# A change to a kernel

A Trainium2 kernel in raw Bass. Each change is traced through the code before it is run; then its result is given, and at the end why.

## The inputs

From the reference program:

~~~python
D_MODEL = 1024
BATCH = 1
SEQ = 256
DEPTH = 2
CHUNK = 64
Q_BLOCK = 128
HEAD_DIM = 64
ATTN_HEADS = D_MODEL // 128
CONV_GROUPS = D_MODEL // 256
HGRN_HEADS = D_MODEL // 256
CONV_WIDTH = 3
ATTN_W = ATTN_HEADS * HEAD_DIM
CONV_C = CONV_GROUPS * HEAD_DIM
HGRN_W = HGRN_HEADS * HEAD_DIM
D_MIX = ATTN_W + CONV_C + HGRN_W
IN_SIZES = (ATTN_W, ATTN_W, ATTN_W, ATTN_HEADS,
            CONV_C, CONV_C, CONV_C,
            HGRN_W, HGRN_W, HGRN_W, HGRN_W)
D_IN = sum(IN_SIZES)
IN_SPLITS = [int(v) for v in np.cumsum(IN_SIZES)[:-1]]
D_FF = (7 * D_MODEL) // 2
N_EXPERTS = 8
TOP_K = 2
N_DENSE = (DEPTH + 1) // 2
N_MOE = DEPTH // 2
EPS = 1e-6
FORGET_BIAS_MEAN = 3.0
MASK_VALUE = -1e30
MASK_LOG_DECAY = -1e4
TINY = 1e-30
GRID_W = 64
A_HEADS = 8
A_KV_HEADS = 2
A_GROUP = A_HEADS // A_KV_HEADS
A_HEAD_DIM = 64
AXIAL_THETA = 10000.0
B_HEADS = 8
B_QK_DIM = 32
B_V_DIM = 2 * B_QK_DIM
B_ROT_DIM = B_QK_DIM // 4
ROPE_THETA = 500000.0
C_HEADS = 8
C_Q_RANK = 384
def setup_inputs(seed=0):
    out = dict(first_inputs(seed))
    for name, value in second_inputs(seed + 1).items():
        if name != "x":
            out[name + "_2"] = value
    return out
def setup_inputs(seed=0):
    import zlib
    import numpy as np
    out = dict(_drawn_inputs(seed))
    spreads = {}
    factors = {'hgrn_lb_logits': 6.948,
     'moe_router_b': 4.407,
     'ln1_g_2': 6.103,
     'a_q_norm_2': 8.0,
     'a_k_norm_2': 8.0,
     'b_lambda_2': 5.302,
     'b_subln_2': 8.0,
     'c_q_norm_2': 8.0,
     'c_kv_norm_2': 8.0,
     'ln2_g_2': 3.248,
     'final_g_2': 2.739}
    for name, (base, spread) in spreads.items():
        noise = np.random.default_rng([zlib.crc32(name.encode()), seed]).standard_normal(out[name].shape)
        drawn = base * np.exp(spread * noise) if base else spread * noise
        out[name] = __import__('jax').numpy.asarray(drawn.astype(out[name].dtype))
    for name, factor in factors.items():
        out[name] = (out[name] * factor).astype(out[name].dtype)
    return out
~~~

## The kernel

This version passes the check below. Parts that the changes do not touch are left out, as marked.

~~~python
import itertools
from contextlib import ExitStack
import numpy as np
import concourse.bass as bass
from concourse import mybir
F32 = mybir.dt.float32
F32R = mybir.dt.float32r
ACT = mybir.ActivationFunctionType
ALU = mybir.AluOpType
AX = mybir.AxisListType.X
P = 128
S = 256
NT = S // P
# ... lines 14 to 16 left out
HD = 64
NH = 8
SLOT = [0, 2, 1, 3]
UNIT = 2048
UC = UNIT // DK
# ... lines 22 to 28 left out
LEVELS = 8
PB = 4
SUMS = 6
D_FF = 3584
G1 = D_FF // UC
NE = 8
# ... lines 35 to 37 left out
QW = NOPE + ROT
MIX1 = 17
MIX2 = 37
U_FIRST = 2 * MIX1 + 3 * G1
ROUNDS = S // P
GF = 512
GE = D_FF // GF
NG = NE * GE
PER_G = 6
U_MOE = PER_G * NG
U_SECOND = U_FIRST + U_MOE
U_ALL = U_SECOND + 2 * (MIX2 + 2 * G2)
MOE_ORDER = [0, 1, 2, 3]
# ... lines 51 to 65 left out
    def next(self, k=1):
        self.n += k
        return self.n
# ... lines 69 to 71 left out
    def next(self, sem, k=1):
        return self.of.setdefault(sem.name, Count()).next(k)
    def now(self, sem):
        return self.of.setdefault(sem.name, Count()).n
class Heads:
    def __init__(self, pair, value, place, dst, keys=S, bias=None, decay=None, less=None):
        self.pair, self.value, self.place, self.dst = pair, value, place, dst
        self.keys, self.bias, self.decay, self.less = keys, bias, decay, less
class Projection:
    def __init__(self, dst, tokens=False, scale=1.0, func=ACT.Copy, then=None, layer=None, wide=None):
        self.dst, self.tokens, self.scale, self.func = dst, tokens, scale, func
        self.then, self.layer, self.wide = then, layer, wide
def build(nc, io):
    ctx = ExitStack()
    with ctx:
        def sem(name):
            return ctx.enter_context(nc.semaphore(name))
        x_loaded, small_loaded, tables_loaded, stored = (
            sem(n) for n in ("x_loaded", "small_loaded", "tables_loaded", "out_stored"))
# ... lines 91 to 95 left out
        drained = sem("projection_drained")
        flogit_done, flogit_taken, softplus_done, lsf_ready, dcum_done, decay_taken = (
            sem(n) for n in ("flogit_done", "flogit_taken", "softplus_done", "lsf_ready", "dcum_done",
                             "decay_taken"))
        lb_shifted, lb_exped = sem("lb_shifted"), sem("lb_exped")
        hn_squared, hn_summed, hn_rooted, hn_inverse, hn_spread, hn_applied = (
            sem(n) for n in ("hn_squared", "hn_summed", "hn_rooted", "hn_inverse", "hn_spread",
                             "hn_applied"))
# ... lines 104 to 106 left out
        conv_ready, z_sigmoid, f_clipped, f_logged, decays_ready = (
            sem(n) for n in ("conv_ready", "z_sigmoid", "f_clipped", "f_logged", "decays_ready"))
        rk_turned, rk_ready, cum_done, cum_exped, decayed_ready = (
            sem(n) for n in ("rk_turned", "rk_ready", "cum_done", "cum_exped", "decayed_ready"))
        level_done, level_masked, level_added, cross_done, cross_taken, hgrn_done, hgrn_taken = (
            sem(n) for n in ("level_done", "level_masked", "level_added", "cross_done", "cross_taken",
                             "hgrn_done", "hgrn_taken"))
# ... lines 114 to 139 left out
        top = (nc.sbuf_base + 63) // 64 * 64
        def at(name, shape, offset, dtype=F32):
            return nc.alloc_sbuf_tensor_at(name, shape, dtype, offset=offset)
        def rows(shape):
            n = 4
            for x in shape[1:]:
                n *= x
            return (n + 31) // 32 * 32
# ... lines 148 to 150 left out
            def put(self, name, shape, dtype=F32):
                t = at(name, shape, self.top, dtype)
                self.top += rows(shape)
                return t
# ... lines 155 to 160 left out
        hT = base.put("hT", [P, DK, S])
        at_hhi = base.top
        hhi = base.put("hhi", [P, DK, S], F32R)
        at_hlo = base.top
        hlo = base.put("hlo", [P, DK, S], F32R)
# ... lines 166 to 168 left out
        selT = base.put("selT", [16, DK, P])
        ident = base.put("ident", [P, P])
        ones = base.put("ones", [P, P])
        epsc = base.put("epsc", [P, 1])
        rs = base.put("rs", [16, S])
        small = base.put("small", [P, 512])
        rstd = small[:, 0:S]
        qs1 = base.put("qs1", [P, 1])
        selw = base.put("selw", [P, DK, 16])
# ... lines 178 to 180 left out
        PS = ctx.enter_context(nc.psum_tensor("PS", [P, 8, 512], F32))
        def banks(b, n):
            return PS[:, b:b + n, :].rearrange("p b c -> p (b c)")
        def pair(t, i):
            return t[:, 2 * i:2 * i + 2, :].rearrange("p t s -> p (t s)")
        def flat(t):
            return t[:].rearrange("p t s -> p (t s)")
        c1 = Region(arena)
        tri = c1.put("tri", [P, NT, S])
# ... lines 190 to 192 left out
        bsum = c1.put("bsum", [P, NT, LEVELS * P])
        lmask = c1.put("lmask", [P, LEVELS, P])
# ... lines 195 to 197 left out
        yT = c1.put("yT", [P, DK, S])
        rgs = c1.put("rgs", [P, 2, S])
        rw = Region(c1.top)
        cx = rw.put("cx", [P, 2, S])
        cb = rw.put("cb", [P, 2, S])
        cc1 = rw.put("cc1", [P, 2, S])
        cu = rw.put("cu", [P, 2, S + 2])
        rq = rw.put("rq", [P, 2, S])
        zf = rw.put("zf", [P, NT, S])
        ri = rw.put("ri", [P, NT, S])
        rd = Region(rw.top)
        rk = rd.put("rk", [P, 2, S])
        rkt = rd.put("rkt", [P, NT, S])
        lf = rd.put("lf", [P, NT, S])
        lf2 = rd.put("lf2", [P, NT, S])
        cy = rd.put("cy", [P, 2, S])
        ra = Region(rd.top)
        pb1 = [ra.put(f"pb1{i}", [P, 4, S]) for i in range(PB)]
        pt1 = [ra.put(f"pt1{i}", [P, 4, NT, P]) for i in range(2)]
        qkT = ra.put("qkT", [P, 8, S])
        vtok = ra.put("vtok", [P, NT, 512])
        nd = ra.put("nd", [NH, S])
        lsf = ra.put("lsf", [P, NT, NH])
# ... lines 221 to 231 stand in the diff
        rf = Region(c1.top)
        sil = [rf.put(f"sil{i}", [P, 512]) for i in range(2)]
# ... lines 234 to 296 left out
        def vec1(l, name):
            a, b = V1[name]
            return v1[:, l, a:b]
# ... lines 300 to 310 left out
        def fox_heads(l):
            jobs = []
            for t in range(NT):
                for c in range(2):
                    def head(i, c=c):
                        return 4 * c + SLOT[i]
                    def operands(i, t=t, head=head):
                        h = head(i)
                        lo = HD * (h % 2)
                        return (qkT[lo:lo + HD, h // 2, t * P:(t + 1) * P],
                                qkT[lo:lo + HD, 4 + h // 2, 0:(t + 1) * P])
                    jobs.append(Heads(
                        operands, keys=(t + 1) * P,
                        decay=lambda i, t=t, head=head: (onehot[:, head(i), :], nd[:, 0:(t + 1) * P]),
                        bias=lambda i, t=t, head=head: (dq[:, t, head(i):head(i) + 1], cmask[:, t, 0:(t + 1) * P]),
                        value=lambda i, b, head=head: vtok[:, b, head(i) * HD:(head(i) + 1) * HD],
                        place=lambda i: (HD * (SLOT[i] % 2), SLOT[i] // 2),
                        dst=yT[:, 2 * c:2 * c + 2, t * P:(t + 1) * P]))
            return jobs
# ... lines 330 to 346 left out
        def diff_heads():
            jobs = []
            for t in range(NT):
                for c in range(2):
                    for part in range(2):
                        def operands(h, t, part=part):
                            lo = HD * (h % 2) + 32 * part
# ... lines 354 to 358 left out
        def latent_heads():
            return [four_heads(t, c, lambda h, t: (qc[0:QW, h, t * P:(t + 1) * P], kc[0:QW, h, :]),
# ... lines 361 to 369 stand in the diff
            out += [Projection(pair(cc, i)) for i in range(3)]
            return out + [Projection(pair(sg, i), func=ACT.Sigmoid) for i in range(12)]
        def sync_program(sp):
            def load(s):
                if s >= RAW:
                    sp.wait_ge(lo_ready, s - RAW + 1)
                if U_FIRST <= s < U_SECOND:
                    src = io["wm"][MOE_ORDER[s - U_FIRST]]
                else:
                    src = io["ws"][s if s < U_FIRST else s - U_MOE]
                sp.dma_start(raw[s % RAW][:], src).then_inc(raw_landed[s % RAW], 16)
# ... lines 381 to 409 left out
        def scalar_program(act):
# ... lines 411 to 413 left out
            def after(sem, k=1):
                act.wait_ge(sem, C.next(sem, k))
            def step(ins):
                ins.then_inc(act_chain, 1)
                act.wait_ge(act_chain, C.next(act_chain))
# ... lines 419 to 428 left out
            def norm(i, split=True):
# ... lines 430 to 437 left out
                for j in range(DK // 2):
                    C.next(h_scaled)
                    if split:
                        act.wait_ge(h_scaled, C.now(h_scaled))
                        act.activation(hhi[:, 2 * j:2 * j + 2, :], hT[:, 2 * j:2 * j + 2, :], ACT.Copy).then_inc(h_hi, 1)
            def out_of(bank, dst, scale=1.0, func=ACT.Copy, wide=None):
                act.wait_ge(unit_used, take())
                src = PS[:, bank, :] if wide is None else PS[:, bank, :].rearrange("p (t c) -> p t c", t=wide)
                act.activation(dst, src, func, scale=scale).then_inc(drained, 1)
                C.next(drained)
            def fill(n=1):
# ... lines 449 to 462 stand in the diff
                turns = list(itertools.accumulate(j.value is not None for j in jobs))
                k = 0
                for n in range(len(jobs) + 2):
                    if n < len(jobs):
# ... lines 467 to 469 left out
                        if n >= PB:
                            act.wait_ge(turned, turned_before + turns[n - PB + (jobs[n - PB].value is None)])
# ... lines 472 to 477 left out
                    if n >= 2 and jobs[n - 2].value:
                        after(mixed)
                        act.activation(jobs[n - 2].dst, PS[:, 6, 0:2 * P].rearrange("p (t q) -> p t q", t=2),
                                       ACT.Copy).then_inc(mixed_out, 1)
# ... lines 482 to 484 left out
                    if 1 <= n <= len(jobs) and jobs[n - 1].value:
                        kb = jobs[n - 1].keys // P
                        tp = banks(4, 2).rearrange("p (h b q) -> p h b q", h=4, b=NT)
                        after(turned)
                        if k >= 2:
# ... lines 490 to 508 stand in the diff
                z, a, e = (ft[:, i, :].rearrange("p (t h) -> p t h", t=NT) for i in range(3))
                after(flogit_taken)
# ... lines 511 to 534 stand in the diff
                head_norm(yT[:], DK, 16, 1.0 / HD, hT[:])
                for j in range(DK // 2):
                    after(hn_applied)
                    if j == 3:
                        after(y_gated)
# ... lines 540 to 545 stand in the diff
                    take()
                    act.wait_ge(unit_used, used)
                    act.activation(sil[i][:], PS[:, 4 + 2 * i, :], ACT.Silu).then_inc(silu_done, 1)
                    after(act_mult)
                    act.activation(ahi[i][:], sil[i][:].rearrange("p (t s) -> p t s", t=2), ACT.Copy).then_inc(ff_hi, 1)
# ... lines 551 to 666 left out
            def relu_ffn():
                def up(g):
# ... lines 669 to 672 left out
                    act.activation(bhi[i][:], rl[i][:].rearrange("p (t s) -> p t s", t=2), ACT.Copy).then_inc(ff_hi, 1)
# ... lines 674 to 679 left out
            after(x_loaded, 32)
# ... lines 681 to 687 stand in the diff
            norm(2)
            first_mixer(1)
# ... lines 690 to 692 left out
            act.activation(ex, ex, ACT.Exp).then_inc(logits_exped, 1)
            after(rows_done)
            act.activation(rows_hi_T[:].rearrange("p t d -> p (t d)"), banks(0, 4), ACT.Copy).then_inc(rows_hi, 1)
# ... lines 696 to 710 left out
        def vector_program(dve):
# ... lines 712 to 714 left out
            def after(sem, k=1):
                dve.wait_ge(sem, C.next(sem, k))
            def step(ins):
                ins.then_inc(dve_chain, 1)
                dve.wait_ge(dve_chain, C.next(dve_chain))
# ... lines 720 to 743 left out
            def drain():
                take()
                C.next(drained)
            def fill(n=1):
# ... lines 748 to 762 stand in the diff
                    for t in range(t0, min(t0 + 2, nt)):
                        ins = dve.scalar_tensor_tensor(
                            out=dst[:, t, :], in0=dst[:, t, :], scalar=gain(t),
# ... lines 766 to 771 stand in the diff
                wide = lambda x: x[0:n, :].unsqueeze(1).to_broadcast([n, nt, S])
                fill()
                fill()
                after(rope_turned)
                dve.tensor_tensor(tmp, out[0:n, 0:nt, :], wide(sin), ALU.mult).then_inc(rope_taken, 1)
                step(dve.tensor_tensor(buf, buf, wide(cos), ALU.mult))
                after(rope_taken)
                dve.tensor_tensor(buf, buf, tmp, ALU.add).then_inc(rope_done, 1)
# ... lines 780 to 819 left out
            def lower_bounds():
                a, b = lbw[:, 0, :], lbw[:, 1, :]
                m, t = pb1[0][:, 0, :], pb1[0][:, 1, :]
                step(dve.tensor_tensor(m, a, b, ALU.max))
                step(dve.tensor_tensor(a, a, m, ALU.subtract))
                dve.tensor_tensor(b, b, m, ALU.subtract).then_inc(lb_shifted, 1)
                after(lb_exped)
                step(dve.tensor_tensor(t, a, b, ALU.add))
                step(dve.reciprocal(t, t))
                step(dve.tensor_tensor(a, a, t, ALU.mult))
                step(dve.tensor_tensor(b, b, t, ALU.mult))
                step(dve.tensor_tensor(lbl[:, 0, :], a, a, ALU.subtract))
                step(dve.tensor_tensor(t, a, b, ALU.add))
                step(dve.tensor_tensor(lbl[:, 1, :], t, a, ALU.subtract))
                step(dve.tensor_scalar(lbw[:], lbl[:], -1.0, 1.0, ALU.mult, ALU.add))
            def short_conv(l):
                w = vec1(l, "conv").rearrange("p (t j) -> p t j", t=2)
                dve.wait_ge(drained, C.now(drained))
                dve.memset(cu[:, :, 0:2], 0.0)
                step(dve.tensor_tensor(cu[:, :, 2:2 + S], cc1[:], cx[:], ALU.mult))
                for t in range(2):
                    step(dve.tensor_scalar(cy[:, t, :], cu[:, t, 0:S], w[:, t, 0:1], None, ALU.mult))
                    for j in (1, 2):
# ... lines 843 to 849 stand in the diff
                step(dve.tensor_tensor(lf[:], lf[:], om, ALU.mult))
                step(dve.tensor_tensor(lf[:], lf[:], lb, ALU.add))
                dve.tensor_tensor(rkt[:], rkt[:], om, ALU.mult)
# ... lines 853 to 897 stand in the diff
                dve.tensor_tensor(pair(yT, 3), pair(yT, 3), flat(rgs), ALU.mult).then_inc(y_gated, 1)
                for j in range(DK // 2):
                    ts = slice(2 * j, 2 * j + 2)
                    after(y_hi)
# ... lines 902 to 914 stand in the diff
                dve.tensor_tensor(out, out, PS[:, j, :], ALU.add).then_inc(x_added, 1)
# ... lines 916 to 1138 left out
            dve.memset(epsc[:], EPS).then_inc(consts_set, 1)
            after(x_loaded, 32)
# ... lines 1141 to 1147 stand in the diff
            norm(2)
            first_mixer(1)
# ... lines 1150 to 1166 left out
        def tensor_program(pe):
# ... lines 1168 to 1172 left out
            def after(sem, k=1):
                pe.wait_ge(sem, C.next(sem, k))
            def empty(b, n, sem):
                emptied[b:b + n] = [(sem, C.next(sem))] * n
            def claim(b, n=1):
                for sem, value in dict.fromkeys(x for x in emptied[b:b + n] if x):
                    pe.wait_ge(sem, value)
                emptied[b:b + n] = [None] * n
            def mm(out, a, b, start, stop):
                return pe.matmul(out, a, b, start=start, stop=stop, skip_group_check=True)
# ... lines 1183 to 1190 left out
            def arrive(k):
                if k in coming:
                    pe.wait_ge(*coming.pop(k))
# ... lines 1194 to 1198 left out
            def unit_T(bank, hi, lo):
                w_hi, w_lo = take()
                claim(bank)
                wh, wl = by_k(w_hi, DK, UC), by_k(w_lo, DK, UC)
                for f in range(2):
                    for k in range(DK):
                        arrive(k)
                        cs = slice(f * P, (f + 1) * P)
                        ins = mm3(PS[:, bank, f * S:(f + 1) * S], wh[:, k, cs], wl[:, k, cs], hi[:, k, :], lo[:, k, :],
                                  k == 0, k == DK - 1)
                ins.then_inc(unit_used, 1)
            def unit_tok(bank, hi, lo):
                w_hi, w_lo = take()
                claim(bank)
                wh, wl = by_k(w_hi, DK, UC), by_k(w_lo, DK, UC)
                for t in range(NT):
                    for k in range(DK):
                        ts = slice(t * P, (t + 1) * P)
                        ins = mm3(PS[:, bank, t * UC:(t + 1) * UC], hi[:, k, ts], lo[:, k, ts], wh[:, k, :], wl[:, k, :],
                                  k == 0, k == DK - 1)
                ins.then_inc(unit_used, 1)
            def fill(n=1):
                for _ in range(min(n, len(fillers))):
                    f = fillers.pop(0)
                    (unit_tok if f.tokens else unit_T)(7, hhi, hlo)
                    empty(7, 1, drained)
            def norm(i, split=True):
# ... lines 1226 to 1230 left out
                ins.then_inc(summed, 1)
                empty(SUMS, 1, rooted)
# ... lines 1233 to 1247 stand in the diff
                    claim(b)
                    for t in range(t0, min(t0 + 2, nt)):
# ... lines 1250 to 1255 stand in the diff
                    ins = mm(out[0:n, t, :], tables["rot" + which][0:n, 0:n], buf[:, t, :], True, True)
                ins.then_inc(rope_turned, 1)
                empty(0, (nt + 1) // 2, rope_taken)
                fill()
            def attention(jobs, pbs, pts, fill_every=1):
# ... lines 1261 to 1263 left out
                for n in range(len(jobs) + 2):
# ... lines 1265 to 1293 left out
                    if 1 <= n <= len(jobs) and jobs[n - 1].value:
# ... lines 1295 to 1300 left out
                            for b in range(j.keys // P):
                                ins = pe.transpose(tp[:, i, b, :], buf[:, i, b * P:(b + 1) * P], ident[:])
# ... lines 1303 to 1380 stand in the diff
                for h in range(4):
                    lo = HD * (h % 2)
                    for t in range(NT):
                        out = PS[lo:lo + HD, 5, (h // 2) * S + t * P:(h // 2) * S + (t + 1) * P]
                        hs = slice((h % 2 * 2 + h // 2) * P, (h % 2 * 2 + h // 2 + 1) * P)
                        vs = slice(h * HD, (h + 1) * HD)
                        if t:
                            mm(out, ri[:, 0, vs], aX[:, hs], True, False)
# ... lines 1389 to 1394 stand in the diff
            def project_to_x(hi, lo):
                for j in range(DK // 2):
# ... lines 1397 to 1702 left out
    bsum = np.zeros((P, NT, LEVELS, P), f)
    lmask = np.zeros((P, LEVELS, P), f)
# ... lines 1705 to 1742 left out
    selw = np.zeros((P, DK, 16), f)
# ... lines 1744 to 1750 left out
def k_units(w, cols=UC):
    K, N = w.shape
    return w.reshape(K // P, P, N // cols, cols).transpose(2, 1, 0, 3).reshape(N // cols, P, -1)
# ... lines 1754 to 1760 left out
def pack(inp):
    f = np.float32
    units = []
# ... lines 1764 to 1772 stand in the diff
            units += pipelined(a, down_units(inp["ffn_w_down"][0]))
# ... lines 1774 to 1793 left out
    wide = lambda w: w.reshape(NE, 2, 4, P, GE, GF).transpose(0, 4, 1, 3, 2, 5).reshape(NE, GE, 2, P, UNIT)
# ... lines 1795 to 1801 left out
        wf = w_in[l][:, 1536:1544].reshape(DK, P, NH).transpose(1, 0, 2).reshape(P, -1)
        conv = inp["conv_w"][l].reshape(3, 2, P).transpose(2, 1, 0).reshape(P, 6)
# ... lines 1804 to 1821 left out
def kernel(**inputs):
# ... lines 1823 to 1826 left out
    io = {k: nc.dram_tensor(f"in_{k}", a.shape, F32, kind="ExternalInput").ap() for k, a in arrays.items()}
    io["out"] = nc.dram_tensor("out_T", (P, DK, S), F32, kind="ExternalOutput").ap()
# ... lines 1829 to 1832 left out
~~~

## The check

Each version is built for the chip and then run in the instruction-level simulator with its race detector on. The run must end, and the outputs must be finite and agree with the reference within bounds. A version can fail by a data race, a semaphore race, a deadlock, NaN or inf, wrong values, a read of memory that it has not written, or a refusal by the build. The simulator fills memory that was never written with NaN and refuses most reads of bytes that still belong to an earlier tile.

## Change 1, to the kernel above

~~~diff
--- before.py
+++ after.py
@@ -221,11 +221,13 @@
         dq = ra.put("dq", [P, NT, NH])
         ft = ra.put("ft", [P, 3, NT * NH])
         rh = Region(rd.top)
-        qe = [rh.put(f"qe{t}", [P, 2, LEVELS, P]) for t in range(NT)]
-        ke = [rh.put(f"ke{t}", [P, 2, LEVELS, P]) for t in range(NT)]
-        aT = rh.put("aT", [P, NT, 512])
-        aX = hT[:, 2:4, :].rearrange("p t s -> p (t s)")
-        am = hT[:, 0:2, :].rearrange("p t s -> p (t s)")
+        qe = rh.put("qe", [P, 2, LEVELS, P])
+        ke = rh.put("ke", [P, 2, LEVELS, P])
+        kx = rh.put("kx", [P, 2, P])
+        assert rh.top <= rd.top + (PB + 2) * rows([P, 4, S])
+        aT = yT[:, 0:4, :].rearrange("p (t a) s -> p t (a s)", t=NT)
+        aX = cy[:].rearrange("p t s -> p (t s)")
+        am = lf2[:].rearrange("p t s -> p (t s)")
         ry = Region(rw.top)
         yhi = ry.put("yhi", [P, DK, S], F32R)
         ylo = ry.put("ylo", [P, DK, S], F32R)
@@ -361,9 +363,7 @@
                                lambda h, b: vc[:, b, h * HD:(h + 1) * HD], 8)
                     for t in range(NT) for c in range(2)]
         def waiting_projections1(l):
-            return [Projection(flat(zf), tokens=True, then="decays", layer=l), Projection(flat(cx)), Projection(flat(cb)),
-                    Projection(flat(cc1), then="conv", layer=l), Projection(flat(rq), func=ACT.Silu),
-                    Projection(flat(ri), tokens=True), Projection(flat(rgs), func=ACT.Silu)]
+            return [Projection(flat(cc1), then="conv", layer=l), Projection(flat(rgs), func=ACT.Silu)]
         def waiting_projections2():
             out = [Projection(pair(qkb, i), scale=32 ** -0.5 if i < 2 else 1.0) for i in range(4)]
             out += [Projection(vb[:, :, i * UC:(i + 1) * UC], tokens=True, wide=NT) for i in range(2)]
@@ -449,14 +449,16 @@
                 for _ in range(min(n, len(fillers))):
                     f = fillers.pop(0)
                     out_of(7, f.dst, f.scale, f.func, f.wide)
-                    if f.then == "decays":
-                        decays()
+            def head_square(src, sq):
+                act.activation(sq, src, ACT.Square).then_inc(hn_squared, 1)
+            def head_root(bank, rows_, scale):
+                after(hn_summed)
+                act.activation(rs[0:rows_, :], PS[0:rows_, bank, 0:S], ACT.Sqrt, bias=epsc[0:rows_, :],
+                               scale=scale).then_inc(hn_rooted, 1)
             def head_norm(src, nt, rows_, scale, sq):
-                act.activation(sq, src, ACT.Square).then_inc(hn_squared, 1)
+                head_square(src, sq)
                 fill()
-                after(hn_summed)
-                act.activation(rs[0:rows_, :], PS[0:rows_, SUMS, 0:S], ACT.Sqrt, bias=epsc[0:rows_, :],
-                               scale=scale).then_inc(hn_rooted, 1)
+                head_root(SUMS, rows_, scale)
                 fill()
             def attention(jobs, pbs, pts, fill_every=1):
                 turned_before, mixed_before = C.now(turned), C.now(mixed)
@@ -490,19 +492,11 @@
                             act.wait_ge(mixed, mixed_before + k - 1)
                         act.activation(pts[k % 2][:, :, 0:kb, :], tp[:, :, 0:kb, :], ACT.Copy).then_inc(pt_ready, 1)
                         k += 1
-            def decays():
+            def first_mixer(l):
+                out_of(6, flat(zf))
                 act.wait_ge(drained, C.now(drained))
                 act.activation(flat(lf), flat(zf), ACT.Sigmoid).then_inc(z_sigmoid, 1)
                 act.activation(flat(rkt), flat(zf), ACT.Sigmoid, scale=-1.0).then_inc(z_sigmoid, 1)
-                after(f_clipped)
-                act.activation(lf[:], lf[:], ACT.Ln).then_inc(f_logged, 1)
-                act.activation(lf2[:], lf2[:], ACT.Ln).then_inc(f_logged, 1)
-            def first_mixer(l):
-                for i in range(4):
-                    out_of(4 + i % 2, pair(qkT, i))
-                for i in range(2):
-                    out_of(4 + i, vtok[:, :, i * UC:(i + 1) * UC], wide=NT)
-                fillers.extend(waiting_projections1(l))
                 if l == 0:
                     after(lb_shifted)
                     act.activation(lbw[:], lbw[:], ACT.Exp).then_inc(lb_exped, 1)
@@ -511,24 +505,38 @@
                 step(act.activation(a, z, ACT.Abs))
                 step(act.activation(e, a, ACT.Exp, scale=-1.0))
                 act.activation(a, e, ACT.Ln, bias=1.0).then_inc(softplus_done, 1)
+                after(f_clipped)
+                act.activation(lf[:], lf[:], ACT.Ln).then_inc(f_logged, 1)
+                act.activation(lf2[:], lf2[:], ACT.Ln).then_inc(f_logged, 1)
+                out_of(7, flat(rq), func=ACT.Silu)
+                out_of(6, flat(ri))
                 after(dcum_done)
-                act.activation(dq[:], PS[:, 6, 0:NT * NH].rearrange("p (t h) -> p t h", t=NT),
+                act.activation(dq[:], PS[:, 5, 0:NT * NH].rearrange("p (t h) -> p t h", t=NT),
                                ACT.Copy).then_inc(decay_taken, 1)
-                act.activation(nd[:], PS[0:NH, 7, 0:S], ACT.Copy, scale=-1.0).then_inc(decay_taken, 1)
+                act.activation(nd[:], PS[0:NH, 4, 0:S], ACT.Copy, scale=-1.0).then_inc(decay_taken, 1)
+                out_of(7, pair(qkT, 0))
+                after(rk_turned)
+                act.activation(flat(rk), PS[:, 4, :], ACT.Copy).then_inc(rk_ready, 1)
+                cum_exp()
+                out_of(6, pair(qkT, 1))
+                out_of(7, pair(qkT, 2))
+                out_of(6, pair(qkT, 3))
                 act.wait_ge(drained, C.now(drained))
-                head_norm(qkT[:], 8, 16, 1.0 / HD, hT[:])
+                head_square(qkT[:], hT[:])
+                cum_exp()
+                out_of(7, vtok[:, :, 0:UC], wide=NT)
+                head_root(5, 16, 1.0 / HD)
                 C.next(hn_applied, 4)
+                out_of(6, vtok[:, :, UC:2 * UC], wide=NT)
+                out_of(7, flat(cx))
+                after(cross_done)
+                act.activation(aX.rearrange("p (b s) -> p b s", b=2), PS[:, 0:2, 0:2 * P], ACT.Copy).then_inc(cross_taken, 1)
+                out_of(6, flat(cb))
+                after(hgrn_done)
+                act.activation(pair(yT, 3), PS[:, 5, :], ACT.Copy).then_inc(hgrn_taken, 1)
+                fillers.extend(waiting_projections1(l))
                 attention(fox_heads(l), pb1, pt1)
                 fill(len(fillers))
-                after(rk_turned)
-                act.activation(flat(rk), PS[:, 6, :], ACT.Copy).then_inc(rk_ready, 1)
-                for t in range(NT):
-                    after(cum_done)
-                    act.activation(qe[t][:].rearrange("p g l s -> p (g l s)"), banks(4 * t, 4), ACT.Exp).then_inc(cum_exped, 1)
-                after(cross_done)
-                act.activation(aX.rearrange("p (b s) -> p b s", b=2), PS[:, 0:2, 0:2 * P], ACT.Copy).then_inc(cross_taken, 1)
-                after(hgrn_done)
-                act.activation(pair(yT, 3), PS[:, 5, :], ACT.Copy).then_inc(hgrn_taken, 1)
                 after(hgrn_taken)
                 act.wait_ge(mixed_out, C.now(mixed_out))
                 after(conv_ready)
@@ -540,6 +548,9 @@
                     act.activation(yhi[:, 2 * j:2 * j + 2, :], yT[:, 2 * j:2 * j + 2, :], ACT.Copy).then_inc(y_hi, 1)
                 for j in range(DK // 2):
                     take()
+            def cum_exp():
+                after(cum_done)
+                act.activation(qe[:].rearrange("p g l s -> p (g l s)"), banks(0, 4), ACT.Exp).then_inc(cum_exped, 1)
             def swiglu():
                 def up(g):
                     i, used = g % 2, take()
@@ -681,7 +692,6 @@
             split_hi(0)
             split_hi(1)
             norm(0)
-            after(small_loaded, 16 * 12)
             first_mixer(0)
             norm(1)
             swiglu()
@@ -748,15 +758,12 @@
                 for _ in range(min(n, len(fillers))):
                     f = fillers.pop(0)
                     drain()
-                    if f.then == "decays":
-                        decays(f.layer)
                     if f.then == "conv":
                         short_conv(f.layer)
-            def head_norm(dst, nt, rows_, gain, banks4):
-                fill()
+            def head_inverse(rows_):
                 after(hn_rooted)
                 dve.reciprocal(rs[0:rows_, :], rs[0:rows_, :]).then_inc(hn_inverse, 1)
-                fill()
+            def head_apply(dst, nt, gain, banks4):
                 for t0 in range(0, nt, 2):
                     b = banks4[(t0 // 2) % len(banks4)]
                     after(hn_spread)
@@ -766,6 +773,11 @@
                             in1=PS[:, b, (t - t0) * S:(t - t0 + 1) * S], op0=ALU.mult, op1=ALU.mult)
                     ins.then_inc(hn_applied, 1)
                     C.next(hn_applied)
+            def head_norm(dst, nt, rows_, gain, banks4):
+                fill()
+                head_inverse(rows_)
+                fill()
+                head_apply(dst, nt, gain, banks4)
             def rope(buf, nt, n, which, tmp):
                 cos, sin = tables["cos" + which], tables["sin" + which]
                 out = banks(0, (nt + 1) // 2).rearrange("p (t s) -> p t s", s=S)
@@ -843,7 +855,37 @@
                         step(dve.scalar_tensor_tensor(out=cy[:, t, :], in0=cu[:, t, j:j + S], scalar=w[:, t, j:j + 1],
                                                       in1=cy[:, t, :], op0=ALU.mult, op1=ALU.add))
                 dve.tensor_tensor(pair(yT, 2), flat(cb), flat(cy), ALU.mult).then_inc(conv_ready, 1)
-            def decays(l):
+            def levels(t, vs):
+                for v in vs:
+                    b = v % 2 * 2
+                    after(level_done)
+                    mask = lmask[:, v, :].unsqueeze(1).unsqueeze(1).to_broadcast([P, 2, 2, P])
+                    dst = aT[:, t, :] if v == 0 else am
+                    dve.tensor_tensor(dst.rearrange("p (b g s) -> p b g s", b=2, g=2),
+                                      PS[:, b:b + 2, 0:2 * P].rearrange("p b (g s) -> p b g s", g=2), mask,
+                                      ALU.mult).then_inc(level_masked, 1)
+                    after(level_masked)
+                    if v:
+                        dve.tensor_tensor(aT[:, t, :], aT[:, t, :], am[:], ALU.add).then_inc(level_added, 1)
+                        after(level_added)
+            def decayed(t):
+                after(cum_exped)
+                for g in range(2):
+                    over = lambda x: x[:, g, t * P:(t + 1) * P].unsqueeze(1).to_broadcast([P, LEVELS, P])
+                    step(dve.tensor_tensor(ke[:, g], qe[:, g], over(rk), ALU.mult))
+                    ins = dve.tensor_tensor(qe[:, g], qe[:, g], over(rq), ALU.mult)
+                ins.then_inc(decayed_ready, 1)
+                C.next(decayed_ready)
+            def first_mixer(l):
+                drain()
+                z, a, e = (ft[:, i, :].rearrange("p (t h) -> p t h", t=NT) for i in range(3))
+                fb = vec1(l, "fbias").unsqueeze(1).to_broadcast([P, NT, NH])
+                after(flogit_done)
+                dve.tensor_tensor(z, PS[:, 5, 0:NT * NH].rearrange("p (t h) -> p t h", t=NT), fb,
+                                  ALU.add).then_inc(flogit_taken, 1)
+                if l == 0:
+                    after(small_loaded, 16 * 12)
+                    lower_bounds()
                 lb = lbl[:, l, :].unsqueeze(1).to_broadcast([P, NT, S])
                 om = lbw[:, l, :].unsqueeze(1).to_broadcast([P, NT, S])
                 after(z_sigmoid, 2)
@@ -853,45 +895,39 @@
                 step(dve.tensor_scalar(lf2[:], lf[:], TINY, 1.0 / LN_CUT, ALU.max, ALU.mult))
                 dve.tensor_scalar(lf2[:], lf2[:], 1.0, None, ALU.min)
                 dve.tensor_scalar(lf[:], lf[:], LN_CUT, None, ALU.max).then_inc(f_clipped, 1)
-                after(f_logged, 2)
-                dve.tensor_tensor(lf[:], lf[:], lf2[:], ALU.add).then_inc(decays_ready, 1)
-            def first_mixer(l):
-                for i in range(6):
-                    drain()
-                fillers.extend(waiting_projections1(l))
-                step(dve.tensor_scalar(qs1[:], vec1(l, "qg"), HD ** -0.5, None, ALU.mult))
-                if l == 0:
-                    lower_bounds()
-                z, a, e = (ft[:, i, :].rearrange("p (t h) -> p t h", t=NT) for i in range(3))
-                fb = vec1(l, "fbias").unsqueeze(1).to_broadcast([P, NT, NH])
-                after(flogit_done)
-                dve.tensor_tensor(z, PS[:, 6, 0:NT * NH].rearrange("p (t h) -> p t h", t=NT), fb,
-                                  ALU.add).then_inc(flogit_taken, 1)
                 after(softplus_done)
                 dve.scalar_tensor_tensor(out=lsf[:], in0=z, scalar=0.0, in1=a, op0=ALU.min,
                                          op1=ALU.subtract).then_inc(lsf_ready, 1)
-                head_norm(qkT, 8, 16, lambda t: qs1[:] if t < 4 else vec1(l, "kg"), [4, 5])
+                after(f_logged, 2)
+                dve.tensor_tensor(lf[:], lf[:], lf2[:], ALU.add).then_inc(decays_ready, 1)
+                drain()
+                drain()
+                drain()
+                step(dve.tensor_scalar(qs1[:], vec1(l, "qg"), HD ** -0.5, None, ALU.mult))
+                drain()
+                after(rk_ready)
+                decayed(0)
+                levels(0, (0, 1, 2))
+                drain()
+                levels(0, (3, 4, 5))
+                drain()
+                levels(0, (6, 7))
+                dve.wait_ge(decayed_ready, C.now(decayed_ready))
+                step(dve.tensor_copy(kx[:], ke[:, :, LEVELS - 1, :]))
+                drain()
+                decayed(1)
+                levels(1, (0, 1))
+                head_inverse(16)
+                drain()
+                head_apply(qkT, 8, lambda t: qs1[:] if t < 4 else vec1(l, "kg"), [4, 5])
+                levels(1, (2, 3, 4))
+                drain()
+                levels(1, (5, 6, 7))
+                drain()
                 after(decay_taken, 2)
+                fillers.extend(waiting_projections1(l))
                 attention(fox_heads(l), pb1)
                 fill(len(fillers))
-                after(rk_ready)
-                for t in range(NT):
-                    if t == 0:
-                        decayed(0)
-                    for v in range(LEVELS):
-                        b = v % 4 * 2
-                        after(level_done)
-                        mask = lmask[:, v, :].unsqueeze(1).unsqueeze(1).to_broadcast([P, 2, 2, P])
-                        dst = aT[:, t, :] if v == 0 else am
-                        dve.tensor_tensor(dst.rearrange("p (b g s) -> p b g s", b=2, g=2),
-                                          PS[:, b:b + 2, 0:2 * P].rearrange("p b (g s) -> p b g s", g=2), mask,
-                                          ALU.mult).then_inc(level_masked, 1)
-                        after(level_masked)
-                        if v:
-                            dve.tensor_tensor(aT[:, t, :], aT[:, t, :], am[:], ALU.add).then_inc(level_added, 1)
-                            after(level_added)
-                        if t == 0 and v == 1:
-                            decayed(1)
                 g = vec1(l, "mix_gain")
                 head_norm(yT, DK, 16, lambda t: g[:, t:t + 1], [4, 5])
                 dve.wait_ge(hn_applied, C.now(hn_applied))
@@ -902,13 +938,6 @@
                     dve.tensor_tensor(ylo[:, ts, :], yT[:, ts, :], yhi[:, ts, :].bitcast(F32),
                                       ALU.subtract).then_inc(y_split, 1)
                 project_to_x()
-            def decayed(t):
-                after(cum_exped)
-                for g in range(2):
-                    over = lambda x: x[:, g, t * P:(t + 1) * P].unsqueeze(1).to_broadcast([P, LEVELS, P])
-                    step(dve.tensor_tensor(ke[t][:, g], qe[t][:, g], over(rk), ALU.mult))
-                    ins = dve.tensor_tensor(qe[t][:, g], qe[t][:, g], over(rq), ALU.mult)
-                ins.then_inc(decayed_ready, 1)
             def add_to_x(j, used):
                 out = pair(xT, j)
                 dve.wait_ge(unit_used, used)
@@ -1141,7 +1170,6 @@
             split_lo(0)
             split_lo(1)
             norm(0)
-            after(small_loaded, 16 * 12)
             first_mixer(0)
             norm(1)
             swiglu()
@@ -1233,15 +1261,14 @@
                 C.next(h_scaled, 4)
                 if split:
                     split_in_pairs(h_ready)
-            def head_norm(nt, sel_of, selT_of, rows_, sq, banks4):
-                fill()
-                claim(SUMS)
+            def head_sums(nt, sel_of, rows_, sq, bank):
+                claim(bank)
                 after(hn_squared)
                 for t in range(nt):
-                    ins = mm(PS[0:rows_, SUMS, 0:S], sel_of(t), sq[:, t, :], t == 0, t == nt - 1)
+                    ins = mm(PS[0:rows_, bank, 0:S], sel_of(t), sq[:, t, :], t == 0, t == nt - 1)
                 ins.then_inc(hn_summed, 1)
-                empty(SUMS, 1, hn_rooted)
-                fill()
+                empty(bank, 1, hn_rooted)
+            def head_spread(nt, selT_of, rows_, banks4):
                 after(hn_inverse)
                 for t0 in range(0, nt, 2):
                     b = banks4[(t0 // 2) % len(banks4)]
@@ -1250,6 +1277,11 @@
                         ins = mm(PS[:, b, (t - t0) * S:(t - t0 + 1) * S], selT_of(t), rs[0:rows_, :], True, True)
                     ins.then_inc(hn_spread, 1)
                     empty(b, 1, hn_applied)
+            def head_norm(nt, sel_of, selT_of, rows_, sq, banks4):
+                fill()
+                head_sums(nt, sel_of, rows_, sq, SUMS)
+                fill()
+                head_spread(nt, selT_of, rows_, banks4)
             def rope(buf, nt, n, which):
                 out = banks(0, (nt + 1) // 2).rearrange("p (t s) -> p t s", s=S)
                 for t in range(nt):
@@ -1303,78 +1335,70 @@
                         ins.then_inc(turned, 1)
                         turns += 1
                         emptied[4:6] = [(pt_ready, C.now(pt_ready) + turns - weighs)] * 2
-            def first_mixer(l):
-                for i in range(4):
-                    unit_T(4 + i % 2, hhi, hlo)
-                    empty(4 + i % 2, 1, drained)
-                for i in range(2):
-                    unit_tok(4 + i, hhi, hlo)
-                    empty(4 + i, 1, drained)
-                fillers.extend(waiting_projections1(l))
-                if l == 0:
-                    after(small_loaded, 16 * 12)
+            def project(unit, bank):
+                unit(bank, hhi, hlo)
+                empty(bank, 1, drained)
+            def forget_logits(l):
                 wf = vec1(l, "wf").rearrange("p (k h) -> p k h", k=DK)
-                claim(6)
+                claim(5)
                 pe.wait_ge(h_scaled, C.now(h_scaled))
                 for t in range(NT):
                     for k in range(DK):
-                        ins = mm(PS[:, 6, t * NH:(t + 1) * NH], hT[:, k, t * P:(t + 1) * P], wf[:, k, :],
+                        ins = mm(PS[:, 5, t * NH:(t + 1) * NH], hT[:, k, t * P:(t + 1) * P], wf[:, k, :],
                                  k == 0, k == DK - 1)
                 ins.then_inc(flogit_done, 1)
-                empty(6, 1, flogit_taken)
-                claim(6)
-                claim(7)
+                empty(5, 1, flogit_taken)
+            def forget_sums():
+                claim(4, 2)
                 after(lsf_ready)
                 for t in range(NT):
                     for b in range(t + 1):
-                        mm(PS[:, 6, t * NH:(t + 1) * NH], tri[:, b, t * P:(t + 1) * P], lsf[:, b, :], b == 0, b == t)
+                        mm(PS[:, 5, t * NH:(t + 1) * NH], tri[:, b, t * P:(t + 1) * P], lsf[:, b, :], b == 0, b == t)
                 for b in range(NT):
-                    ins = mm(PS[0:NH, 7, 0:S], lsf[:, b, :], tri[:, b, :], b == 0, b == NT - 1)
+                    ins = mm(PS[0:NH, 4, 0:S], lsf[:, b, :], tri[:, b, :], b == 0, b == NT - 1)
                 ins.then_inc(dcum_done, 1)
-                C.next(decay_taken)
-                empty(6, 2, decay_taken)
-                decay_taken_now = C.now(decay_taken)
-                head_norm(8, lambda t: selw[:, t, :], lambda t: selT[:, t, :], 16, hT, [4, 5])
-                pe.wait_ge(decay_taken, decay_taken_now)
-                pe.wait_ge(hn_applied, C.now(hn_applied))
-                attention(fox_heads(l), pb1, pt1)
-                fill(len(fillers))
-                claim(6)
+                empty(5, 1, decay_taken)
+                empty(4, 1, decay_taken)
+            def keys_turned():
+                claim(4)
                 after(decays_ready)
-                kp = PS[:, 6, :].rearrange("p (g s) -> p g s", g=2)
+                kp = PS[:, 4, :].rearrange("p (g s) -> p g s", g=2)
                 for g in range(2):
                     for t in range(NT):
                         ins = pe.transpose(kp[:, g, t * P:(t + 1) * P], rkt[:, t, g * P:(g + 1) * P], ident[:])
                 ins.then_inc(rk_turned, 1)
-                empty(6, 1, rk_ready)
-                for t in range(NT):
-                    claim(4 * t, 4)
-                    for g in range(2):
-                        for c in range(2):
-                            ins = mm(PS[:, 4 * t + 2 * g + c, :], lf[:, t, g * P:(g + 1) * P],
-                                     bsum[:, t, c * 512:(c + 1) * 512], True, True)
-                    ins.then_inc(cum_done, 1)
-                    empty(4 * t, 4, cum_exped)
-                for t in range(NT):
-                    after(decayed_ready)
-                    for v in range(LEVELS):
-                        b = v % 4 * 2
-                        claim(b, 2)
-                        for h in range(4):
-                            lo, g = HD * (h % 2), h // 2
-                            own = v == LEVELS - 1
-                            k_in = rk[lo:lo + HD, g, t * P:(t + 1) * P] if own else ke[t][lo:lo + HD, g, v, :]
-                            q_in = rq[lo:lo + HD, g, t * P:(t + 1) * P] if own else qe[t][lo:lo + HD, g, v, :]
-                            ins = mm(PS[:, b + h % 2, g * P:(g + 1) * P], k_in, q_in, True, True)
-                        ins.then_inc(level_done, 1)
-                        empty(b, 2, level_masked)
+                empty(4, 1, rk_ready)
+            def decay_sums(t):
+                claim(0, 4)
+                for g in range(2):
+                    for c in range(2):
+                        ins = mm(PS[:, 2 * g + c, :], lf[:, t, g * P:(g + 1) * P], bsum[:, t, c * 512:(c + 1) * 512],
+                                 True, True)
+                ins.then_inc(cum_done, 1)
+                empty(0, 4, cum_exped)
+            def levels(t, vs):
+                for v in vs:
+                    if v == 0:
+                        after(decayed_ready)
+                    b = v % 2 * 2
+                    claim(b, 2)
+                    for h in range(4):
+                        lo, g = HD * (h % 2), h // 2
+                        own = v == LEVELS - 1
+                        k_in = rk[lo:lo + HD, g, t * P:(t + 1) * P] if own else ke[lo:lo + HD, g, v, :]
+                        q_in = rq[lo:lo + HD, g, t * P:(t + 1) * P] if own else qe[lo:lo + HD, g, v, :]
+                        ins = mm(PS[:, b + h % 2, g * P:(g + 1) * P], k_in, q_in, True, True)
+                    ins.then_inc(level_done, 1)
+                    empty(b, 2, level_masked)
+            def across():
                 claim(0, 2)
                 for h in range(4):
                     lo, g = HD * (h % 2), h // 2
-                    ins = mm(PS[:, h % 2, g * P:(g + 1) * P], ke[0][lo:lo + HD, g, LEVELS - 1, :],
-                             qe[1][lo:lo + HD, g, LEVELS - 1, :], True, True)
+                    ins = mm(PS[:, h % 2, g * P:(g + 1) * P], kx[lo:lo + HD, g, :], qe[lo:lo + HD, g, LEVELS - 1, :],
+                             True, True)
                 ins.then_inc(cross_done, 1)
                 empty(0, 2, cross_taken)
+            def recurrence_out():
                 claim(5)
                 after(level_added, NT * (LEVELS - 1))
                 pe.wait_ge(cross_taken, C.now(cross_taken))
@@ -1389,6 +1413,40 @@
                         ins = mm(out, ri[:, t, vs], aT[:, t, hs], t == 0, True)
                 ins.then_inc(hgrn_done, 1)
                 empty(5, 1, hgrn_taken)
+            def first_mixer(l):
+                project(unit_tok, 6)
+                forget_logits(l)
+                project(unit_T, 7)
+                project(unit_tok, 6)
+                if l == 0:
+                    after(small_loaded, 16 * 12)
+                forget_sums()
+                project(unit_T, 7)
+                keys_turned()
+                decay_sums(0)
+                project(unit_T, 6)
+                levels(0, (0, 1, 2))
+                project(unit_T, 7)
+                levels(0, (3, 4, 5))
+                project(unit_T, 6)
+                levels(0, (6, 7))
+                decay_sums(1)
+                project(unit_tok, 7)
+                head_sums(8, lambda t: selw[:, t, :], 16, hT, 5)
+                levels(1, (0, 1))
+                project(unit_tok, 6)
+                head_spread(8, lambda t: selT[:, t, :], 16, [4, 5])
+                levels(1, (2, 3, 4))
+                project(unit_T, 7)
+                levels(1, (5, 6, 7))
+                across()
+                project(unit_T, 6)
+                recurrence_out()
+                fillers.extend(waiting_projections1(l))
+                pe.wait_ge(hn_applied, C.now(hn_applied))
+                pe.wait_ge(decay_taken, C.now(decay_taken))
+                attention(fox_heads(l), pb1, pt1)
+                fill(len(fillers))
                 head_norm(DK, lambda t: selw[:, t, :], lambda t: selT[:, t, :], 16, hT, [4, 5])
                 split_in_pairs(y_split)
                 project_to_x(yhi, ylo)
@@ -1764,9 +1822,9 @@
     w_in, w_out = inp["w_in"], inp["w_out"]
     for l in range(DEPTH):
         w = w_in[l]
-        units.append(k_units(w[:, 0:1536]))
-        rest = k_units(w[:, 1544:1544 + 1792])
-        units.append(rest[[4, 0, 1, 2, 3, 5, 6]])
+        qkv = k_units(w[:, 0:1536])
+        c_x, c_b, c_c, r_q, r_f, r_i, r_g = k_units(w[:, 1544:1544 + 1792])
+        units.append(np.stack([r_f, r_q, r_i, *qkv, c_x, c_b, c_c, r_g]))
         units.append(k_units(w_out[l]))
         if l == 0:
             a = np.stack([k_units(inp["ffn_w_gate"][0]), k_units(inp["ffn_w_up"][0])], 1)
~~~

### Trace

1. The diff in order.
 - Layout: `qe`, `ke` become single buffers and `kx` is new. `aT` moves onto `yT[:, 0:4]`, `aX` onto `cy`, `am` onto `lf2`.
 - `waiting_projections1`: seven projections become two, `cc1` and `rgs`.
 - ACT: `decays` is inlined, `head_norm` is split, explicit `out_of(6/7, ...)` calls and `cum_exp` appear, and the wait `small_loaded` goes.
 - DVE: `head_inverse`/`head_apply`, `levels`, `decayed` and a new `first_mixer`; the `small_loaded` wait moves inside it.
 - PE: `head_sums`/`head_spread`, `project`, `forget_logits` (bank 5), `forget_sums` (banks 4 and 5), `keys_turned` (bank 4), `decay_sums` (banks 0-3), `levels` (pairs 0-1 and 2-3), `across`, `recurrence_out`, and a new order.
 - `pack`: units are reordered as `r_f, r_q, r_i, *qkv, c_x, c_b, c_c, r_g`.

2. Space. `qe` is 2*8*128*4 = 8192 B, `ke` 8192 B, `kx` 1024 B, together 17408 B. The assert allows 6*4096 = 24576 B, which is `pb1` plus `pt1`, so `qkT` behind them is untouched. The views of `yT`, `cy` and `lf2` each hold the elements needed (2*512, 512, 512).

3. Unit order. PE consumes tok6, T7, tok6, T7, T6, T7, T6, tok7, tok6, T7, T6, then two fillers. ACT drains zf(6), rq(7), ri(6), qk0(7), qk1(6), qk2(7), qk3(6), v0(7), v1(6), cx(7), cb(6), then cc1 and rgs. The old index list `[4, 0, 1, 2, 3, 5, 6]` gives f=4, q=3, i=5, which agrees with the new unpacking. Thirteen units plus four output units is `MIX1` = 17. DVE drains 1+3+1+1+1+1+1+1+1 = 11 times before the fillers, which matches.

4. Could the new interleaving deadlock? PE needs `flogit_taken`, `lsf_ready` and `decays_ready`. DVE gives the last of them, `decays_ready`, after `z_sigmoid`, `lb_exped`, `softplus_done` and `f_logged`, all of which ACT issues before draining unit 1. For bank 7, unit 3 needs only unit 1 drained. Levels (0,1,2) need `decayed(0)`, hence `rk_ready` and `cum_exped`, which ACT issues before unit 4's drain. `decay_sums(1)` claims banks 0-3 after the masks of v=6 and v=7; ACT reaches its second `cum_exp` after unit 6. No printed cycle appears; the body of `take` is left out.

5. Does reuse of `qe`/`ke` overwrite live data? The second `cum_exp` waits `cum_done`, attached to a PE matmul after all t=0 levels. The Trainium skill on TensorE says matmuls complete in program order, so those reads are over. `kx` is copied after `decayed_ready` and before `decayed(1)`; PE reads it after the second `decayed_ready`. This is ordered.

6. `aX` on `cy`: `short_conv` writes `cy` only after the cc1 drain, whose unit follows `recurrence_out` on PE. `aT` on `yT[:, 0:4]`: attention's output copies come after `hgrn_done` on ACT. `am` on `lf2`: DVE itself read `lf2` before `decays_ready`, and `am` is written after a later `level_done`. All three close.

7. Decay banks. `empty(5, 1, decay_taken)` takes value 1 and bank 4 value 2; ACT copies `dq` from bank 5 first and `nd` from bank 4 second. Correct. `head_sums` on bank 5 claims value 1, and `head_spread` claims bank 4 by `rk_ready` and bank 5 by `hn_rooted`.

8. `small_loaded`: PE now reads `vec1(l, "wf")`, and DVE reads `fbias`, before that wait in layer 0. Which semaphore covers `v1` is in omitted lines of the sync program. This cannot be decided and is not counted.

9. Who orders the first unit against the split of `h`? PE `norm` ends with `if split: split_in_pairs(h_ready)`, and ACT writes `hhi` a pair at a time with `.then_inc(h_hi, 1)`. The waits on PE are held in `coming` and taken by `arrive(k)`: `if k in coming: pe.wait_ge(*coming.pop(k))`. In the printed code `unit_T` calls `arrive(k)` inside its k loop before `mm3` reads `hi[:, k, :]`. `unit_tok` has the same loop without `arrive(k)`: it goes from `for k in range(DK)` to `ts = slice(...)` and `mm3(... hi[:, k, ts], lo[:, k, ts] ...)`.

10. Before the change, the first mixer began with `unit_T(4 + i % 2, hhi, hlo)`, so its first pass popped k = 0..7 and every later `unit_tok` was covered. After it, the first call is `project(unit_tok, 6)`. Trip t=0, k=0 reads `hhi[:, 0, 0:128]` and `hlo`; k=3 reads the second pair; k=7 reads the last. None takes the entries in `coming`. They are popped only in `project(unit_T, 7)`, after this unit and `forget_logits`.

11. Could another wait cover it? `take()` receives no k and returns weights `w_hi, w_lo`; `claim(6)` concerns who emptied PSUM bank 6, and in layer 0 nothing of the split. `forget_logits` waits `h_scaled` only after the unit, and `h_scaled` covers `hT`, not all the splits. The norm's own PE work ends at `summed`, which precedes the root, the scaling and both splits on ACT and DVE. So the printed lines leave the ACT writes of `hhi` and the DVE writes of `hlo` unordered with PE's reads. The engines run independently, synchronised only by semaphores, as the Trainium skill's architecture overview says.

12. Weighing. The new reads of `hhi` and `hlo` by the first `unit_tok` meet concurrent writes in layer 0, at the very first unit, and again in layer 1. Early reads could also show never-written bytes or NaN, but the missing order exists on every schedule and the race detector is on. The expected failure is a data race on `hhi`/`hlo`. The remaining doubt is whether an omitted line makes PE wait for the splits elsewhere.

Verdict before the run: it fails with a data race (chance of passing: 10 in 100).

### Result

The version read memory that it had not written, or went out of bounds.

~~~text
RuntimeError: Attempt to read data for sbuf tensor hhi_62 (id: 19) accessed memory that's uninitialized
~~~

## Trying a fix

Steps 9 to 11 found this fault. The uninitialized read of `hhi_62` is the layer 0 read of `hi[:, k, ts]` in `project(unit_tok, 6)`, made without `arrive(k)`. The repair supplies that call inside `unit_tok`, so either unit kind may come first, in both layers.

~~~diff
--- before.py
+++ after.py
@@ -1242,4 +1242,5 @@
                 for t in range(NT):
                     for k in range(DK):
+                        arrive(k)
                         ts = slice(t * P, (t + 1) * P)
                         ins = mm3(PS[:, bank, t * UC:(t + 1) * UC], hi[:, k, ts], lo[:, k, ts], wh[:, k, :], wl[:, k, :],
~~~

The first token pass now takes each entry of `coming` before `mm3` reads that slice; later calls find none and change no count. The waited-for splits precede the first drain on ACT and DVE, so no cycle is added. The main risk is a hidden fault: `forget_logits` and `fbias` read `v1` before the wait on `small_loaded`, and the load that fills `v1` is left out. The many moved buffers and banks add a little doubt. Chance of passing: 77 in 100.

The patched version passed the check.

The run confirms that the missing wait was the fault and that no second fault stops this check, which includes the `v1` reads that the forecast doubted; the patched version was not run on a chip. The patch cures the fault: any wait still pending for slice `k` is taken before `mm3` reads that slice, nothing of the change is given up, and a call that finds no entry in `coming` adds no wait. The lines that fill `coming` are left out, so that its waits cover the splits of both `hhi` and `hlo` rests on the kernel before the change and on the passing run. The printed lines show no other place to mend.

## Why change 1 failed

The deciding rule comes from the message: in the simulator a matmul may not read bytes of an SBUF tensor before they are written. Before the change `unit_T` ran first after the norm and took the pending waits, which protected the `unit_tok` calls behind it. The added call restores that order and does not merely quiet the check. A chip could be harmed as well: the Trainium skill's architecture overview says that engines synchronise only through semaphores, so the matmuls could take stale bytes.

The trace in hindsight. Steps 9 to 11 reached the cause. The `claim(6)` that step 11 names waits for `rooted`, because `SUMS` is 6 and `norm` ends its sums with `empty(SUMS, 1, rooted)`. That wait ends before the scaling and the splits, so it does not cover them.

Step 12 ranked the outcome wrongly: "The expected failure is a data race". It set the never-written read aside as something early reads "could also show", assuming without a check that the race would be reported first. The printed order favoured the unwritten read: the scaling and the copy into `hhi` still lie ahead when `rooted` arrives, `first_mixer(0)` is the first mixer, and `hhi` has its own place in `base`, so no printed line fills it earlier. In layer 1 the same gap would meet the earlier contents, so "again in layer 1" holds for a race or stale values, not for this message.

Step 10 also stated that the first pass "popped k = 0..7"; the keys of `coming` are not printed, so that count was unsupported. The doubt of step 8 about `v1` did not show as a fault in the run of the patched version.

To carry over. When a reordering puts a different helper first after a producer, check that this helper takes the deferred waits the old first one took, or that another wait covers its reads. If the buffer has had no earlier writer and the reader runs ahead of the producer chain, forecast an unwritten read rather than a race.
